# A change to a kernel

A Trainium2 kernel in raw Bass. Each change is traced through the code before it is run; then its result is given, and at the end why.

## The inputs

From the reference program:

~~~python
D_MODEL = 1024
BATCH = 1
SEQ = 256
DEPTH = 2
HEAD_DIM = 64
BLOCK_Q = 128
ROPE_THETA = 10000.0
LN_EPS = 1e-5
N_SB_HEADS = D_MODEL // (2 * HEAD_DIM)
N_DSA_HEADS = D_MODEL // (2 * HEAD_DIM)
N_IDX_HEADS = 4
IDX_DIM = 64
DSA_TOPK_MAX = 256
N_DIFF_HEADS = D_MODEL // (2 * HEAD_DIM)
DIFF_DIM = HEAD_DIM
D_FF = ((-(-8 * D_MODEL // 3)) + 255) // 256 * 256
SB_W = N_SB_HEADS * HEAD_DIM
DSA_W = N_DSA_HEADS * HEAD_DIM
EVEN_SPLITS = (SB_W, SB_W, SB_W, DSA_W, HEAD_DIM, HEAD_DIM, N_IDX_HEADS * IDX_DIM, IDX_DIM, N_IDX_HEADS)
EVEN_IN = sum(EVEN_SPLITS)
EVEN_OUT = SB_W + DSA_W
DIFF_W = N_DIFF_HEADS * 2 * DIFF_DIM
N_EVEN = (DEPTH + 1) // 2
N_ODD = DEPTH // 2
ALPHA = (2 * DEPTH) ** 0.25
BETA = (8 * DEPTH) ** -0.25
F32 = jnp.float32
DEPTH_2 = 1
N_META = 16
HGRN_HEADS = 8
HGRN_EXPAND = 128
HGRN_FDIM = HGRN_HEADS * HGRN_EXPAND
HGRN_VDIM = D_MODEL
HGRN_HEAD_V = HGRN_VDIM // HGRN_HEADS
CONV_DIM = D_MODEL
CONV_WIDTH = 3
D_FF_2 = 2816
FFN_CONV_WIDTH = 3
def setup_inputs(seed=0):
    out = dict(first_inputs(seed))
    for name, value in second_inputs(seed + 1).items():
        if name != "x":
            out[name + "_2"] = value
    return out
def setup_inputs(seed=0):
    import zlib
    import numpy as np
    out = dict(_drawn_inputs(seed))
    spreads = {}
    factors = {'lam_q1': 187.456,
     'lam_k1': 36.576,
     'lam_q2': 8.0,
     'lam_k2': 8.0,
     'subln_g': 8.0,
     'lb_param_2': 8.0,
     'attn_norm_w_2': 2.86,
     'hgrn_norm_w_2': 31.603,
     'ffn_norm_w_2': 13.736,
     'ffn_conv_b_2': 20.764,
     'final_norm_w_2': 21.499}
    for name, (base, spread) in spreads.items():
        noise = np.random.default_rng([zlib.crc32(name.encode()), seed]).standard_normal(out[name].shape)
        drawn = base * np.exp(spread * noise) if base else spread * noise
        out[name] = jnp.asarray(drawn.astype(out[name].dtype))
    for name, factor in factors.items():
        out[name] = (out[name] * factor).astype(out[name].dtype)
    return out
~~~

## The kernel

This version passes the check below. Parts that the changes do not touch are left out, as marked.

~~~python
# ... lines 1 to 3 stand in the diff
from concourse import mybir
F32 = mybir.dt.float32
F32R = mybir.dt.float32r
U32 = mybir.dt.uint32
I32 = mybir.dt.int32
ACT = mybir.ActivationFunctionType
ALU = mybir.AluOpType
D = 1024
S = 256
NK = 8
NFF = 22
NMETA = 16
ALPHA = 4 ** 0.25
LN_EPS = 1e-5
EPS2 = 1e-6
LAMBDA_INIT = 0.8 - 0.6 * math.exp(-0.3)
# ... lines 20 to 38 stand in the diff
    COL[_n] = NCOL
    NCOL += _w
CST = {"ident": 0, "negu": 128, "causal": 256, "quad": 384, "inv": 512, "sgn": 513, "one": 514, "eps1": 515,
# ... lines 42 to 44 left out
class Prog:
    def __init__(self, nc):
# ... lines 47 to 49 left out
        self.sem = {e: nc.alloc_semaphore("s_" + e) for e in self.q}
# ... lines 51 to 53 left out
        self.now = 0
        self.due = []
        self.nseq = 0
    def _waits(self, eng, w):
# ... lines 58 to 67 left out
        for key, val in need.items():
            if self.seen[eng].get(key, 0) < val:
                self.seen[eng][key] = val
                sem = self.sem[key] if key in self.sem else self.dsem[key]
                self.q[eng].append(lambda e, s=sem, v=val: e.wait_ge(s, v))
    def put(self, eng, fn, w=None, sig=True):
        self._waits(eng, w)
        if not sig:
            self.q[eng].append(fn)
            return None
        self.cnt[eng] += 1
        self.q[eng].append(lambda e, f=fn, s=self.sem[eng]: f(e).then_inc(s, 1))
        return (eng, self.cnt[eng])
    def dma(self, eng, key, pairs, w=None):
        if key not in self.dsem:
            self.dsem[key] = self.nc.alloc_semaphore("d_" + key)
            self.dcnt[key] = 0
        prev = (key, self.dcnt[key]) if self.dcnt[key] else None
        self._waits(eng, [w, prev])
        for out, in_ in pairs:
            self.dcnt[key] += 16
            self.q[eng].append(lambda e, o=out, i=in_, s=self.dsem[key]: e.dma_start(o, i).then_inc(s, 16))
        return (key, self.dcnt[key])
    def act(self, out, in_, func, w=None, **kw):
        return self.put("act", lambda e: e.activation(out, in_, func, **kw), w)
    def cp(self, eng, out, in_, w=None):
        return self.put(eng, lambda e: e.tensor_copy(out, in_), w)
    def tt(self, eng, out, a, b, op, w=None):
        return self.put(eng, lambda e: e.tensor_tensor(out, a, b, op), w)
    def ts(self, eng, out, a, s1, s2, op0, op1, w=None):
        return self.put(eng, lambda e: e.tensor_scalar(out, a, s1, s2, op0, op1), w)
    def ts1(self, eng, out, a, s1, op0, w=None):
        return self.put(eng, lambda e: e.tensor_scalar(out, a, s1, None, op0), w)
    def stt(self, out, a, s, b, op0, op1, w=None):
        return self.put("dve", lambda e: e.scalar_tensor_tensor(out, a, s, b, op0, op1), w)
    def mm(self, out, lhsT, rhs, start, stop, w=None, sig=False):
        return self.put("pe", lambda e: e.matmul(out, lhsT, rhs, start=start, stop=stop, skip_group_check=True), w, sig)
    def tr(self, out, in_, ident, w=None, sig=False):
        return self.put("pe", lambda e: e.transpose(out, in_, ident), w, sig)
    def later(self, ticks, fn, rank=0):
        self.nseq += 1
        self.due.append((self.now + ticks, rank, self.nseq, fn))
# ... lines 110 to 121 left out
class Weights:
    def __init__(self, P, plan, raw, whi, wlo, on_mod, on_modpe, force):
        self.P, self.plan, self.raw, self.whi, self.wlo = P, plan, raw, whi, wlo
        self.on_mod, self.on_modpe, self.force = on_mod, on_modpe, force
        self.loaded = {}
# ... lines 127 to 130 left out
        self.next_slab = 0
# ... lines 132 to 138 left out
        for _ in range(NRAW):
# ... lines 140 to 144 left out
    def _load(self):
# ... lines 146 to 149 left out
        slot = s % NRAW
        kind, src, _ = self.plan[s]
        dst = self.raw[slot][:, :]
        if len(src.shape) == 3:
            dst = dst.rearrange("p (a n) -> p a n", a=src.shape[1])
        self.loaded[s] = self.P.dma("sp", "raw%d" % slot, [(dst, src)], self.rawfree[slot])
        self.next_load += 1
    def free_raw(self, s, tok):
        self.rawfree[s % NRAW] = tok
        self._release(s)
    def _prep(self):
# ... lines 161 to 166 stand in the diff
            return
        if kind == "mod":
            self.rawfree[slot] = self.on_mod(self.raw[slot], info, self.loaded[s])
            self.next_slab += 1
# ... lines 171 to 173 left out
        src = self.raw[slot][:, self.half * 1024:(self.half + 1) * 1024]
        hi = self.whi[:, r * 1024:(r + 1) * 1024]
        lo = self.wlo[:, r * 1024:(r + 1) * 1024]
        ta = P.act(hi, src, ACT.Copy, [self.loaded[s], self.ringfree[r]])
        tl = P.tt("dve", lo, src, hi.bitcast(F32), ALU.subtract, [ta, self.loaded[s], self.ringfree[r]])
# ... lines 179 to 191 left out
    def pump(self, ahead):
        for _ in range(PACE):
            if self.next_slab >= len(self.plan) or self.next_slab not in self.loaded:
                return
            room = self.nprep < min(self.ndone + RING, self.ntake + ahead)
            mod = self.plan[self.next_slab][0] in ("mod", "modpe") and self.nprep < self.ntake + ahead + 1
# ... lines 198 to 207 stand in the diff
        r = u % RING
        return self.whi[:, r * 1024:(r + 1) * 1024], self.wlo[:, r * 1024:(r + 1) * 1024], self.ready.pop(u)
    def done(self, tok):
        u = self.ndone
        self.ringfree[u % RING] = tok
        self.ndone += 1
        if u in self.keep:
            s = self.keep.pop(u)
            self.rawfree[s % NRAW].append(tok)
            self._release(s)
def program(nc, ar, out):
    P = Prog(nc)
    pos = [16512]
    def place(name, shape, dt=F32, at=None):
        n = 4
        for d in shape[1:]:
            n *= d
        n = (n + 31) // 32 * 32
        if at is None:
            off = pos[0]
            pos[0] += n
        else:
            off = at[0]
            at[0] += n
            assert at[0] <= at[1], (name, at)
        return nc.alloc_sbuf_tensor_at(name, shape, dt, offset=off)
    whi = place("whi", [128, RING * 1024], F32R)
    wlo = place("wlo", [128, RING * 1024], F32R)
    raw = [place("raw%d" % i, [128, 2048]) for i in range(NRAW)]
    hhi = place("hhi", [128, NK, 272], F32R)
    hlo = place("hlo", [128, NK, 272], F32R)
    abase = pos[0]
    ahi = place("ahi", [128, NFF, S], F32R)
    tail1 = [abase + 8 * 1024, abase + NFF * 1024]
    abase = pos[0]
    alo = place("alo", [128, NFF, S], F32R)
    tail2 = [abase + 8 * 1024, abase + NFF * 1024]
    x = place("x", [128, 2, D])
    xn = place("xn", [128, 2, D])
    ytmp = place("ytmp", [128, 2, 512])
    hw = place("hw", [128, NK, 128])
    gate = place("gate", [128, D])
    rowgb = place("rowgb", [128, 2, D])
    rowg, rowb = rowgb[:, 0, :], rowgb[:, 1, :]
    mbase = pos[0]
# ... lines 253 to 259 stand in the diff
    cos = place("cos", [128, S])
    sin = place("sin", [128, S])
    ones = place("ones", [128, 128])
# ... lines 263 to 266 left out
    smal = place("smal", [128, 64])
    bank = [nc.alloc_psum_tensor("bank%d" % i, [128, 512], F32) for i in range(8)]
    bfree = [None] * 8
    ident = cst[:, 0:128]
    def col(name, i=0, n=1):
        return cols[:, COL[name] + i:COL[name] + i + n]
    def ccol(name):
        return cst[:, CST[name]:CST[name] + 1]
    plan = []
    def mod_slabs(vec, kind="mod"):
        l, v = divmod(vec, 6)
        return [(kind, ar["w_mod"][l, kk * 256:(kk + 1) * 256, v * D:(v + 1) * D].rearrange("(a p) n -> p a n", p=128),
                 (vec, kk)) for kk in range(4)]
# ... lines 280 to 282 left out
    def rows(w, nk, kind="split"):
        return [(kind, w[kk * 256:(kk + 1) * 256, :].rearrange("(a p) n -> p a n", p=128), None)
                for kk in range(nk // 2)]
    def mix(a, b):
        out_ = []
        for i, s in enumerate(a):
            out_.append(s)
            out_ += b[i * len(b) // len(a):(i + 1) * len(b) // len(a)]
# ... lines 291 to 301 stand in the diff
    plan += mix(tiles("wt_odd", 12)[:-2], later_mods[NMF:]) + tiles("wt_odd", 12)[-2:] + rows(ar["w_out_odd"][0], 8)
    plan += tiles("wt_ff", 22, 1)[:4] + mix(tiles("wt_ff", 22, 1)[4:-3], mod_slabs(6 + GF)) + tiles("wt_ff", 22, 1)[-3:] + rows(ar["w_down"][1], 22)
    plan += tiles("wt_in2", 36) + rows(ar["w_out_2"][0], 8, "keep")
    plan += tiles("wt_up2", 22) + rows(ar["w_down_2"][0], 22)
    mod_state = {"n": 0, "accfree": [None, None], "acc": {}, "owner": [None, None]}
    csil = smal[:, 0:8]
    crep = place("crep", [128, NK, 32])
    tcrep = [None]
# ... lines 310 to 312 left out
        vec, kk = info
# ... lines 314 to 335 left out
    MODB = 3
    sb = {"next": 0, "n": 3}
    def ring_bank():
        if sb.get("extra"):
            return sb["extra"].pop(0)
        sb["next"] = (sb["next"] + 1) % sb["n"]
# ... lines 342 to 351 stand in the diff
            return
        while any(wt[1] == info for wt in waiting):
            direct(*waiting.pop(0))
    waiting = []
    def direct(slab, info, tload, freed):
        vec, kk = info
        t = None
        for a in range(2):
            k = 2 * kk + a
            for j in range(4):
                t = P.mm(bank[MODB][32 * j:32 * j + 32, 0:256], crep[:, k, :], slab[:, a * D + 256 * j:a * D + 256 * j + 256],
                         k == 0, k == 7, [tload, tcrep[0], bfree[MODB]], sig=(a == 1 and j == 3))
# ... lines 364 to 374 stand in the diff
        tk = None
        for j in range(4):
# ... lines 377 to 402 stand in the diff
        vec = bias_order.pop(0)
        i = len(bias_order) % 2
        l, v = divmod(vec, 6)
        bias[vec] = i, P.dma("pool", "brow%d" % i, [(brow[i][0:128:32, :], ar["b_mod"][l, v * D:(v + 1) * D].rearrange("(j n) -> j n", j=4))],
                             [mod_state.get(("browfree", i)), tbrow])
    def mod_row(vec, bk, tk):
        l, v = divmod(vec, 6)
        if vec not in bias:
            load_bias()
        i, tb = bias.pop(vec)
        one = 0.0 if v in (SHM, SHF) else 1.0
        g = P.stt(brow[i][:, :], bank[bk][:, 0:256], one, brow[i][:, :], ALU.add, ALU.add, [tk, tb])
        bfree[bk] = g
        growt[vec] = P.dma("pool", "grow%d" % i, [(grow[l, v].rearrange("(j n) -> j n", j=4), brow[i][0:128:32, :])], g)
        mod_state["browfree", i] = growt[vec]
        load_bias()
    growt = {}
    bias = {}
# ... lines 421 to 424 left out
    def poll_mods(*vecs):
        for vec in vecs:
            P.later(1, lambda v=vec: mod_when(v))
# ... lines 428 to 537 stand in the diff
        o = bank[b][:, 0:n1 - n0]
        t = None
        for k in range(NK):
            ks = slice(k * 128, (k + 1) * 128)
            w = [tw, bfree[b], htok[k]]
            P.mm(o, hi[:, ks], hhi[:, k, n0:n1], k == 0, False, w)
            P.mm(o, hi[:, ks], hlo[:, k, n0:n1], False, False)
            t = P.mm(o, lo[:, ks], hhi[:, k, n0:n1], False, k == NK - 1, sig=(k == NK - 1))
        W.done(t)
        return b, t
    def out_product(nk, atok, banks, done, extra=None, between=()):
        kept = []
        side = {}
# ... lines 551 to 574 left out
        for T, c, n in pieces[:started]:
# ... lines 576 to 581 left out
        for i, (T, c, n) in enumerate(pieces):
# ... lines 583 to 593 left out
        cs = slice(c, c + n)
# ... lines 595 to 599 left out
    def when(names, fn):
        if held & set(names):
            P.later(1, lambda: when(names, fn))
        else:
            fn()
    def hold(*names):
        assert not held & set(names)
        held.update(names)
    def release(*names):
        for n in names:
            held.remove(n)
    def await_(name):
        while name in held:
# ... lines 613 to 618 left out
    def split(k, src, w, free=None, n=S):
        ta = P.act(ahi[:, k, 0:n], src, ACT.Copy, [w, free])
# ... lines 621 to 628 left out
        sw, cs = rb["b"][i]
        ps = bank[b]
        fr = rb["free"][i]
        ta = [P.act(sw[32 * j:32 * j + 32, :], ps[32 * (j ^ 1):32 * (j ^ 1) + 32, 0:S], ACT.Copy, [tok, fr]) for j in range(4)]
        tc = P.tt("dve", cs[:, :], ps[:, 0:S], cos[:, :], ALU.mult, [ta, tok, fr, ttab])
        bfree[b] = tc
        tp = P.tt("pool", sw[:, :], sw[:, :], sin[:, :], ALU.mult, [ta, ttab])
# ... lines 636 to 649 left out
    vd = place("vd", [128, 2, 64], at=A1)
# ... lines 651 to 653 left out
    svf = place("svf", [128, S], at=A2)
    zbuf = [[place("z%s%d" % (n, i), [128, 384], at=A2 if i else A3) for n in ("a", "e", "l")] for i in range(2)]
    wbuf = [place("zw%d" % i, [128, 384], at=A3) for i in range(2)]
    sc = [place("sc0", [128, 128], at=A3), place("sc1", [128, 256], at=A3)]
    madd = [place("madd0", [128, 128], at=A3), place("madd1", [128, 256], at=A3)]
    mx = place("mx", [128, 2, 8], at=A3)
    wi = place("wi", [128, 2, 4], at=A3)
# ... lines 661 to 664 left out
    ztf = svf
    free = {}
    res = {}
    o0 = [None] * 8
    def put_res(*key):
# ... lines 670 to 697 stand in the diff
        kt = (K1, K2)
        for T in range(2):
            n = 128 * (T + 1)
            t = None
            for h in range(4):
                bk = 4 + 2 * T + h % 2
# ... lines 704 to 710 left out
        tl = None
# ... lines 712 to 725 left out
        for T in range(2):
# ... lines 727 to 732 left out
        for T in range(2):
# ... lines 734 to 737 left out
        for T in range(2):
# ... lines 739 to 745 left out
    def topk_mask():
        for T in range(2):
            t = P.ts("dve", sc[T][:, :], sc[T][:, :], TAKEN, -NEG, ALU.is_equal, ALU.mult, [res["sc", T]])
            dg = slice(T * 128, (T + 1) * 128)
            t2 = P.stt(madd[T][:, dg], sc[T][:, dg], NEG, cst[:, CST["causal"]:CST["causal"] + 128], ALU.add, ALU.add, [t, tcst])
# ... lines 751 to 757 stand in the diff
        d2 = diag2(tile_)
        return P.put("pool", lambda e: e.affine_select(out=d2, in_=d2, pattern=[[0, 2], [1, 128]], compare_op=ALU.is_gt, fill=0.0,
# ... lines 760 to 821 left out
    def take_o(k, t):
        o = bank[7][:, 0:256]
        ta = P.act(ahi[:, k, :], o, ACT.Copy, [t])
        tl = P.tt("dve", alo[:, k, :], o, ahi[:, k, :].bitcast(F32), ALU.subtract, [ta])
        bfree[7] = tl
        o0[k] = [ta, tl]
# ... lines 828 to 840 stand in the diff
        b, t = gemm(0, S, ht)
        await_("svf")
        hold("svf")
        ta = P.act(svf[:, :], bank[b][:, 0:S], ACT.Copy, [t, free["svf"]])
        bfree[b] = res["svf"] = ta
        P.later(1, lambda f=sb_pair(p): when(["b6"], f))
        P.tick()
    SP2 = ((0, 128), (128, 384))
    def softmax_rows(bk, add, s_, m_, l_, t, fr, r0=0):
        tm = [None, None]
        for T in range(2):
# ... lines 852 to 858 left out
        bfree[bk] = tm
        for T in range(2):
# ... lines 861 to 924 left out
    nst = {"off": 0, "x": [tx, tx], "xnfree": [None, None], "yfree": [None, None], "yi": 0, "rowfree": None, "hwfree": None}
    hrow = hw[:, :, :].rearrange("p k n -> p (k n)")
    HALF = (slice(0, 512), slice(512, 1024))
    PIECES = [(0, 256), (256, 256), (512, 256), (768, 256)]
    def keep_busy(n, b):
        for _ in range(n):
# ... lines 931 to 936 left out
        ta = P.act(o, bank[b][:, 0:n].rearrange("p (k n) -> p k n", k=m), ACT.Copy, [tp])
        return T, k, m, b, tp, ta
    def low(T, k, m, b, tp, ta):
        cs = slice(nst["off"] + T * 128, nst["off"] + T * 128 + 128)
        tl = P.tt("dve", hlo[:, k:k + m, cs], bank[b][:, 0:m * 128].rearrange("p (k n) -> p k n", k=m),
                  hhi[:, k:k + m, cs].bitcast(F32), ALU.subtract, [tp, ta])
        bfree[b] = [ta, tl]
# ... lines 944 to 946 left out
        s_ = stat[:, T, 0:3:2, :] if T == 0 else stat[:, T, :, :]
        ta = P.put("dve", lambda e: e.bn_aggr(mv[:, T, :], s_), ts_)
# ... lines 949 to 952 left out
    def standard(T, cs, t):
        return P.act(xn[:, T, cs], x[:, T, cs], ACT.Identity, [t, nst["xnfree"][T]], scale=rstd[:, T:T + 1], bias=rstd[:, 6 + T:7 + T])
    def residual_ln(nk, atok, banks, first_half):
        st = {0: [], 1: []}
        tr_ = {0: [], 1: []}
        late = []
# ... lines 959 to 971 left out
        def done(T, c, n, src, b, t):
            i = nst["yi"] = 1 - nst["yi"]
            cs = slice(c, c + n)
            ty = P.tt("dve", ytmp[:, i, 0:n], src, gate[:, cs], ALU.mult, [t, gatet[0], nst["yfree"][i]])
            bfree[b] = gatefree[0] = ty
            run()
            t = P.tt("pool" if (T, c) == (0, 0) else "dve", x[:, T, cs], x[:, T, cs], ytmp[:, i, 0:n], ALU.add, [ty, nst["x"][T]])
            nst["yfree"][i] = t
            tr_[T].append(t)
            late.append(lambda: stats(T, c, n, t))
# ... lines 982 to 985 left out
    def layer_norm(nk, atok, banks, trb, which, gvec, R, vsc, vsh):
# ... lines 987 to 1005 left out
        hold_ = {}
# ... lines 1007 to 1011 left out
        ta, tp, tr_ = residual_ln(nk, atok, banks, first_half)
        keep_busy(WARM[0], trb[3])
        r1 = xn[:, 1, :]
        h1, L1 = {}, {}
# ... lines 1016 to 1029 left out
        t_nmr = neg_mean(1, ta, tp)
# ... lines 1031 to 1047 left out
        low(*L01)
        low(*L1[2])
        low(*L1[3])
# ... lines 1051 to 1067 stand in the diff
        r_, q = rstd[:, T:T + 1], sqs[:, T, :]
        if T == 1:
            P.tt("dve", q[:, 0:1], q[:, 0:1], q[:, 2:3], ALU.add, [tq[0], tq[1]])
# ... lines 1071 to 1079 left out
        hold_ = {}
# ... lines 1081 to 1086 left out
        ta, tp, tr_ = residual_ln(nk, atok, banks, first_half)
# ... lines 1088 to 1091 left out
        t1, q1, L1, L0 = [], [], [], []
# ... lines 1093 to 1126 left out
    def residual_rms(nk, atok, banks, trb, rown, trn, extra=None, between=()):
# ... lines 1128 to 1133 left out
        def done(T, c, n, src, b, t):
            t = P.tt("dve", x[:, T, c:c + n], src, x[:, T, c:c + n], ALU.add, [t, nst["x"][T]])
            bfree[b] = t
            i = len(tq[T])
            tx_[T].append(t)
            tq[T].append(square(T, (0, 2, 3, 1)[i] if T else i, c, n, t))
            if T == 1 and i == 0:
                nst["tp0"] = rinv(0, tq[0])
            if T == 1 and i == 1:
                for cc in (0, 512):
                    t = norm(0, cc, 512, nst["tp0"])
                    if trb is None:
                        store(0, cc, 512, t)
                    else:
                        L0.append(turn(0, cc, 512, xn[:, 0, :], trb[cc // 512], t))
            if T == 1 and i == 2 and trb:
                low(*L0[0])
                low(*L0[1])
        out_product(nk, atok, banks, done, extra, between)
        nst["x"] = [tx_[0], tx_[1]]
        tp = rinv(1, tq[1])
# ... lines 1155 to 1160 left out
        L1 = []
# ... lines 1162 to 1170 left out
        at = list(rest)
        hb = [place("hb%d%d" % (l, i), [128, S], at=at) for i in range(3)]
        sg = [place("sg%d%d" % (l, i), [128, S], at=at) for i in range(2)]
# ... lines 1174 to 1213 left out
    free, res = {}, {}
    o1 = [None] * 8
    causal = cst[:, CST["causal"]:CST["causal"] + 128]
    t1 = P.cp("pool", cmask[:, 0:128], causal, [tcst])
    t2 = P.put("pool", lambda e: e.memset(cmask[:, 128:256], 0.0))
    tmask = [t1, t2, P.cp("pool", cmask[:, 256:384], causal, [tcst])]
    def diff_head(h):
# ... lines 1221 to 1230 left out
        def scores():
            tm = []
            for c in range(2):
                r_ = slice(64 * c, 64 * c + 64)
                bk = 4 + c
# ... lines 1236 to 1240 left out
            free["qk", i] = t
            release(("qk", i))
            P.later(DL[1], lambda: weights_(tm))
# ... lines 1244 to 1250 stand in the diff
                t0 = P.ts1("dve", p0[:, a:e_], p0[:, a:e_], l_[:, 0, T:T + 1], ALU.mult, [t, tm[0][T]])
                t1 = P.stt(p0[:, a:e_], p1[:, a:e_], l_[:, 1, T:T + 1], p0[:, a:e_], ALU.mult, ALU.add, [t0, tm[1][T]])
            res["a", i] = t1
# ... lines 1254 to 1262 left out
        def values():
# ... lines 1264 to 1272 left out
            tp = P.tt("pool", ss[i][:, :], ss[i][:, :], mh, ALU.pow, [ts_, tcst])
            tn = [P.act(on[i][:, T, :], o[:, T * 128:(T + 1) * 128], ACT.Copy, [tp, tq[T]], scale=ss[i][:, T:T + 1]) for T in range(2)]
            bfree[7] = tn
            res["on", i] = tn
            P.later(DL[4], finish, DL[6])
        def finish():
            for T in range(2):
# ... lines 1280 to 1287 stand in the diff
    for h in range(8):
        i = h % 2
        b, t = gemm(0, S, ht)
# ... lines 1291 to 1301 left out
        bfree[b] = res["vf"]
# ... lines 1303 to 1306 left out
    at = [rest[1] - 6144, rest[1]]
# ... lines 1308 to 1332 left out
    ta = P.act(hhi[:, :, 0:16], hwm[:, :, :], ACT.Copy, [nst["hwm"], ("pe", P.cnt["pe"])])
# ... lines 1334 to 1340 left out
    Kb, Qb, Fb = two("Kb", [128, 272], A1), two("Qb", [128, 272], A1), two("Fb", [128, 272], A1)
    FL = two("FL", [128, 272], A1)
# ... lines 1343 to 1349 left out
    AC = two("AC", [128, 2, 64], A2)
    AA = two("AA", [128, 2, 128], A3)
    AX = two("AX", [128, 128], A3)
    AM = two("AM", [16, 256], A3)
    AMM = two("AMM", [16, 16], A3)
# ... lines 1355 to 1361 left out
    tz = [P.put("pool", lambda e, o=o: e.memset(o, v)) for o, v in
          [(AA[0][:, :, :], 0.0), (AA[1][:, :, :], 0.0), (AC[0][:, :, :], 0.0), (AC[1][:, :, :], 0.0),
           (AMM[0][:, :], 0.0), (AMM[1][:, :], 0.0)] for v in [0.0]]
    tz.append(P.put("pool", lambda e: e.memset(ss3[:, :], 1.0)))
    free, res = {}, {}
    o2 = [None] * 8
    def hgrn(h):
        i = h % 2
        K, Q, F, L, V = Kb[i], Qb[i], Fb[i], FL[i], Vb[i]
# ... lines 1371 to 1460 left out
        def values():
            o = bank[6]
            A, X, M = AA[i], AX[i], AM[i]
# ... lines 1464 to 1516 left out
    for h in range(8):
        i = h % 2
        b, t = gemm(0, 272, ht)
        await_(("KQF", i))
        hold(("KQF", i))
# ... lines 1522 to 1528 stand in the diff
        b, t = gemm(0, 272, ht)
        j, sg_, ta = sigm(b, t, 272)
        res["Q", i] = P.tt("dve", Qb[i][:, :], bank[b][:, 0:272], sg_, ALU.mult, [ta, kf])
# ... lines 1532 to 1640 left out
    P._waits("sp", end)
# ... lines 1642 to 1667 left out
def _layout(I):
# ... lines 1669 to 1683 left out
    A["wt_up2"] = _tile(I["w_up_2"][0], ff)
    A["ln_rows"] = np.ascontiguousarray(np.stack([np.stack([I[n + "_g"][l], I[n + "_b"][l]]) for l in range(2) for n in ("ln_mix", "ln_ffn")]))
    for nm in ("w_mod", "b_mod", "w_out_even", "w_out_odd", "w_down", "w_out_2", "w_down_2",
# ... lines 1687 to 1692 stand in the diff
         "lb": fm(I["lb_param_2"]), "anw": fm(I["attn_norm_w_2"]), "hnw": fm(I["hgrn_norm_w_2"]),
         "conv": fm(I["conv_w_2"]), "fnw": fm(I["ffn_norm_w_2"]), "fconv": fm(I["ffn_conv_w_2"]), "fcb": fm(I["ffn_conv_b_2"])}
    lam = np.zeros((128, 4), f32)
# ... lines 1696 to 1701 stand in the diff
    K = np.zeros((128, NCST), f32)
    p = r(128)
    K[:, 0:128] = np.eye(128)
# ... lines 1705 to 1731 left out
~~~

## The check

Each version is built for the chip and then run in the instruction-level simulator with its race detector on. The run must end, and the outputs must be finite and agree with the reference within bounds. A version can fail by a data race, a semaphore race, a deadlock, NaN or inf, wrong values, a read of memory that it has not written, or a refusal by the build. The simulator fills memory that was never written with NaN and refuses most reads of bytes that still belong to an earlier tile.

## Change 1, to the kernel above

~~~diff
--- before.py
+++ after.py
@@ -1,3 +1,4 @@
+import itertools
 import math
 import numpy as np
 import concourse.bass as bass
@@ -20,19 +21,30 @@
 RING = 6
 PACE = 2
 DS = (1, 0, 0, 2, 1, 0, 0, 0)
-EV = (1, 1)
+LATE = (0, 2, 0, 0, 3, 1, 2, 2, 0, 2, 0, 0)
 STARTED = 2
-HD = (2, 1, 0, 0)
-NMF = 4
+HD = (2, 2, 0, 0)
+NMF = 5
 MW = 4
-DL = (1, 0, 2, 1, 1, -1, 0, 0)
+DL = (1, 0, 2, 1, 1, -1, 1, 0)
 WARM = (0, 0, 0)
+FIRST = 4
+ROT = 1
+ROT2 = 3
+NPU = 2
+MT = 2
+SV = 12
+RD = ((3, 2), (2, 3), (3, 2))
+PR = (0, 0)
+ZT = 2
+IX = 2
+XF = 4
 NRAW = 4
 NEG = -1e30
 FAR = -1e38
 TAKEN = -3e38
 _COLS = [("c", 8), ("bmod", 16), ("subln", 1), ("lam", 4), ("lb", 16), ("anw", 8), ("hnw", 1), ("conv", 24), ("fnw", 8),
-         ("fconv", 66), ("fcb", 22)]
+         ("fconv", 66), ("fcb", 22), ("fourth", 1), ("inv", 1), ("sgn", 1)]
 COL = {}
 NCOL = 0
 for _n, _w in _COLS:
@@ -161,6 +173,10 @@
         P, s = self.P, self.next_slab
         kind, _, info = self.plan[s]
         slot = s % NRAW
+        if kind == "cols":
+            self.next_slab += 1
+            self.free_raw(s, info(self.raw[slot], self.loaded[s]))
+            return
         if kind == "modpe":
             self.next_slab += 1
             self.on_modpe(self.raw[slot], info, self.loaded[s], lambda tok: self.free_raw(s, tok))
@@ -198,10 +214,11 @@
             if not room and not mod:
                 return
             self._prep()
-    def take(self):
+    def take(self, pump=True):
         u = self.ntake
         self.ntake += 1
-        self.pump(RING - 1)
+        if pump:
+            self.pump(RING - 1)
         while u not in self.ready:
             self.force()
             self.pump(RING - 1)
@@ -253,7 +270,6 @@
     macc2 = place("macc2", [128, 2, D])
     macc = [macc2[:, i, :] for i in range(2)]
     brow = [place("brow%d" % i, [128, 256]) for i in range(2)]
-    mrow = brow[0]
     cols = place("cols", [128, NCOL])
     cst = place("cst", [128, NCST])
     mcol = place("mcol", [128, 16])
@@ -291,11 +307,15 @@
         return out_
     SHM, SCM, GM, SHF, SCF, GF = range(6)
     DIRECT = (SCM, SHM, GM, SCF, SHF)
-    for v in DIRECT[:2]:
-        plan += mod_slabs(v, "modpe")
     te, we = tiles("wt_even", 10), rows(ar["w_out_even"][0], 8)
     late = [s for v in DIRECT[2:] for s in mod_slabs(v, "modpe")]
-    plan += te[:EV[0]] + mix(te[EV[0]:] + we[:EV[1]], late) + we[EV[1]:]
+    first = [("cols", ar["w_mod_cols"][k].rearrange("p (a n) -> p a n", a=8), lambda slab, t, k=k: mod_col(k, slab, t)) for k in range(NK)]
+    plan += [first[0], te[0], first[1], te[1]] + first[2:]
+    te = te[2:]
+    for s_, n in zip(te + we, LATE):
+        plan += [s_] + late[:n]
+        late = late[n:]
+    assert not late
     later_mods = [s for v in (6 + GM, 6 + SCF, 6 + SHF) for s in mod_slabs(v)]
     plan += tiles("wt_ff", 22, 0)[:4] + mix(tiles("wt_ff", 22, 0)[4:], [s for v in (GF, 6 + SCM, 6 + SHM) for s in mod_slabs(v)])
     plan += mix(rows(ar["w_down"][0], 22)[:-2], later_mods[:NMF]) + rows(ar["w_down"][0], 22)[-2:]
@@ -342,10 +362,7 @@
         return sb["next"]
     def on_modpe(slab, info, tload, freed):
         waiting.append((slab, info, tload, freed))
-        if mod_state.get("now"):
-            force()
-        else:
-            P.later(2, lambda: force(info))
+        P.later(MT, lambda: force(info))
     def force(info=None):
         if info is None:
             direct(*waiting.pop(0))
@@ -364,11 +381,7 @@
         freed(t)
         if kk == 3:
             pending_mod.remove(vec)
-            mod_finish(vec, MODB, t)
-            if mod_state.get("now"):
-                mod_cols()
-            elif "cols" in mod_state:
-                P.later(1, lambda: mod_cols() if "cols" in mod_state else None)
+            mod_row(vec, MODB, t)
     def mod_rows(vec):
         b, t = modready.pop(vec)
         bk = ring_bank()
@@ -377,26 +390,23 @@
             tk = P.mm(bank[bk][32 * j:32 * j + 32, 0:256], ones[:, 0:32], macc[b][:, 256 * j:256 * j + 256], True, True,
                       [t, bfree[bk], mod_state["ones"]], sig=(j == 3))
         mod_state["accfree"][b] = tk
-        mod_finish(vec, bk, tk)
-    def mod_finish(vec, bk, tk):
-        if vec not in (SCM, SHM):
-            mod_row(vec, bk, tk)
-        else:
-            bfree[bk] = ta = P.act(mrow[:, :], bank[bk][:, 0:256], ACT.Copy, [tk, mod_state.get("mrowfree"), tbrow])
-            mod_state["cols"] = (vec, ta)
-    def mod_cols():
-        vec, ta = mod_state.pop("cols")
-        bk = ring_bank()
-        ps = bank[bk]
-        tk = None
-        for b in range(2):
-            tk = P.tr(ps[:, b * 128:(b + 1) * 128], mrow[:, b * 128:(b + 1) * 128], ident, [ta, bfree[bk], tcst], sig=(b == 1))
-        mod_state["mrowfree"] = tk
-        src = ps[:, 0:256].rearrange("p (b j r) -> p j b r", b=2, j=4)[:, :, :, 0]
-        dst = mcol[:, vec * 8:vec * 8 + 8].rearrange("p (j b) -> p j b", j=4)
-        bias = col("bmod", vec * 8, 8).rearrange("p (j b) -> p j b", j=4)
-        one = 1.0 if vec % 6 in (SCM, SCF) else 0.0
-        bfree[bk] = mcolt[vec] = P.stt(dst, src, one, bias, ALU.add, ALU.add, [tk, tcols])
+        mod_row(vec, bk, tk)
+    def mod_col(k, slab, tload):
+        bk = 5 + k % 2
+        t = None
+        for i in range(2):
+            for j in range(4):
+                kk = 2 * j + i
+                t = P.mm(bank[bk][32 * j:32 * j + 32, 0:256], crep[:, kk, :], slab[:, kk * 256:(kk + 1) * 256], i == 0, i == 1,
+                         [tload, tcrep[0], bfree[bk]], sig=(kk == 7))
+        ta = P.act(mcs[k % 2][:, :], bank[bk][:, 0:256], ACT.Copy, [t, mod_state.get(("mcs", k % 2))])
+        def turn_():
+            for v in range(2):
+                tk = P.mm(bank[bk][:, 256 + v:257 + v], mcs[k % 2][:, v * 128:(v + 1) * 128], col("fourth"), True, True, [ta, tcols], sig=(v == 1))
+            mod_state["mcs", k % 2] = tk
+            bfree[bk] = mcolt[k] = P.tt("dve", mcol[:, k:16:8], bank[bk][:, 256:258], col("bmod", 0, 16)[:, k:16:8], ALU.add, [tk, tbmod[0]])
+        mod_state["turn"] = turn_
+        return t
     def load_bias():
         if not bias_order:
             return
@@ -428,110 +438,161 @@
     def mod_when(vec, n=0):
         if vec not in pending_mod:
             return
-        if n < MW or "cols" in mod_state:
+        if n < MW:
             P.later(1, lambda: mod_when(vec, n + (vec in modready)))
             return
         pending_mod.remove(vec)
         mod_rows(vec)
-        if "cols" in mod_state:
-            P.later(1, lambda: mod_cols() if "cols" in mod_state else None)
     def need_mod(vec):
-        if "cols" in mod_state:
-            mod_cols()
+        while vec in pending_mod and vec in DIRECT:
+            force()
         if vec in pending_mod:
             pending_mod.remove(vec)
             mod_rows(vec)
-            if "cols" in mod_state:
-                mod_cols()
-    pending_mod = set(range(12))
+    pending_mod = set(range(2, 12))
     held = set()
     grow = nc.dram_tensor("mod_rows", (2, 6, D), F32).ap()
     mcolt = {}
+    tbmod = [None]
     gatefree = [None]
     gatet = [None]
     rest = [pos[0], 229344]
-    tcols = P.dma("sp", "cols", [(cols[:, :], ar["cols"])])
-    tcst = P.dma("sp", "cst", [(cst[:, :], ar["cst"])])
     posi = place("posi", [128, S], I32, at=[tail2[0], tail2[1]])
     tp = P.dma("sp", "posi", [(posi[:, :], ar["positions"][0].partition_broadcast(128))])
+    tcols = P.dma("act", "cols", [(cols[:, :], ar["cols"])])
+    xT = place("xT", [128, NK, S], at=[tail1[0], tail1[1]])
+    txT = [P.dma("act", "xT", [(xT[:, 0:XF, :], ar["xT"][:, 0:XF, :])])] * XF
+    W = Weights(P, plan, raw, whi, wlo, on_mod, on_modpe, force)
     tbrow = [P.put("pool", lambda e, i=i: e.memset(brow[i][:, :], 0.0)) for i in range(2)]
-    W = Weights(P, plan, raw, whi, wlo, on_mod, on_modpe, force)
-    xT = place("xT", [128, NK, S], at=[tail1[0], tail1[1]])
-    txT0 = P.dma("sp", "xT", [(xT[:, :, :], ar["xT"])])
-    mod_state["ones"] = P.put("dve", lambda e: e.memset(ones[:, :], 1.0))
+    mod_state["ones"] = P.put("pool", lambda e: e.memset(ones[:, :], 1.0))
     tcsil[0] = P.act(csil, col("c", 0, 8), ACT.Silu, [tcols])
+    tbmod[0] = P.ts1("dve", col("bmod", 8, 8), col("bmod", 8, 8), 1.0, ALU.add, [tcols])
     tcrep[0] = P.cp("dve", crep[:, :, :], csil.unsqueeze(2).to_broadcast([128, NK, 32]), [tcsil[0]])
+    load_bias()
+    load_bias()
+    mcs = [place("mcs%d" % i, [128, 256], at=[tail2[0] + 5120 + 1024 * i, tail2[1]]) for i in range(2)]
     ang = place("ang", [128, 2, S], at=[tail2[0] + 1024, tail2[1]])
     nn = place("nn", [128, 2, S], at=[tail2[0] + 3072, tail2[1]])
-    t = P.cp("dve", ang[:, 0, :], posi[:, :], [tp])
-    t = P.ts1("dve", ang[:, 0, :], ang[:, 0, :], ccol("inv"), ALU.mult, [t, tcst])
-    magic = 1.5 * 2 ** 23
-    parts = []
-    rem = 2 * math.pi
-    for i in range(4):
-        if i < 3:
-            e = math.floor(math.log2(rem))
-            p_ = math.floor(rem / 2.0 ** (e - 11)) * 2.0 ** (e - 11)
+    ttab = []
+    def rotary_tables():
+        t = P.cp("dve", ang[:, 0, :], posi[:, :], [tp])
+        t = P.ts1("dve", ang[:, 0, :], ang[:, 0, :], col("inv"), ALU.mult, [t, tcols])
+        magic = 1.5 * 2 ** 23
+        parts = []
+        rem = 2 * math.pi
+        for i in range(4):
+            if i < 3:
+                e = math.floor(math.log2(rem))
+                p_ = math.floor(rem / 2.0 ** (e - 11)) * 2.0 ** (e - 11)
+            else:
+                p_ = float(np.float32(rem))
+            parts.append(p_)
+            rem -= p_
+        t = P.ts1("dve", nn[:, 0, :], ang[:, 0, :], 1 / (2 * math.pi * 1024), ALU.mult, [t])
+        t = P.ts("dve", nn[:, 0, :], nn[:, 0, :], magic, -magic, ALU.add, ALU.add, [t])
+        for p_ in parts:
+            t = P.stt(ang[:, 0, :], nn[:, 0, :], -p_ * 1024, ang[:, 0, :], ALU.mult, ALU.add, [t])
+        yield
+        t = P.cp("dve", ang[:, 1, :], ang[:, 0, :], [t])
+        ta = P.ts1("dve", nn[:, 0, :], ang[:, 0, :], 1 / (2 * math.pi), ALU.mult, [t])
+        t = P.ts("dve", nn[:, 1, :], ang[:, 1, :], 1 / (2 * math.pi), 0.25, ALU.mult, ALU.add, [t])
+        t = P.ts("dve", nn[:, :, :], nn[:, :, :], magic, -magic, ALU.add, ALU.add, [t, ta])
+        yield
+        for p_ in parts:
+            t = P.stt(ang[:, :, :], nn[:, :, :], -p_, ang[:, :, :], ALU.mult, ALU.add, [t])
+            if p_ == parts[1]:
+                yield
+        yield
+        t = P.ts1("dve", ang[:, 1, :], ang[:, 1, :], math.pi / 2, ALU.add, [t])
+        lim = float(np.nextafter(np.float32(math.pi), np.float32(0)))
+        t = P.ts("dve", ang[:, :, :], ang[:, :, :], lim, -lim, ALU.min, ALU.max, [t])
+        tsin = P.act(sin[:, :], ang[:, 0, :], ACT.Sin, [t])
+        tcos = P.act(cos[:, :], ang[:, 1, :], ACT.Sin, [t])
+        P.put("act", lambda e: e.preload_act_table_set("natural_log_exp_and_others"), sig=False)
+        tsin = P.ts1("pool", sin[:, :], sin[:, :], col("sgn"), ALU.mult, [tsin, tcols])
+        ttab.extend([tsin, tcos])
+    nlam, sgl, prod = smal[:, 8:9], smal[:, 9:10], smal[:, 10:12]
+    lb0, lb1, lbm, lbo = smal[:, 16:24], smal[:, 24:32], smal[:, 32:40], smal[:, 40:48]
+    small = {}
+    def small_vectors():
+        lamc = col("lam", 0, 4).rearrange("p (a b) -> p a b", b=2)
+        t = P.tt("dve", prod, lamc[:, :, 0], lamc[:, :, 1], ALU.mult, [tcols])
+        t = P.mm(bank[4][:, 0:2], ones[:, :], prod, True, True, [t, mod_state["ones"]], sig=True)
+        bfree[4] = t = P.act(prod, bank[4][:, 0:2], ACT.Exp, [t])
+        t = P.tt("dve", nlam, prod[:, 1:2], prod[:, 0:1], ALU.subtract, [t])
+        yield
+        small["lam"] = P.ts1("dve", nlam, nlam, -LAMBDA_INIT, ALU.add, [t])
+        small["sg"] = P.ts1("dve", sgl, col("subln"), 1.0 - LAMBDA_INIT, ALU.mult, [tcols])
+        t = P.tt("dve", lbm, col("lb", 0, 8), col("lb", 8, 8), ALU.max, [tcols])
+        t0 = P.tt("dve", lb0, col("lb", 0, 8), lbm, ALU.subtract, [t])
+        t1 = P.tt("dve", lb1, col("lb", 8, 8), lbm, ALU.subtract, [t])
+        yield
+        t0 = P.act(lb0, lb0, ACT.Exp, [t0])
+        t1 = P.act(lb1, lb1, ACT.Exp, [t1])
+        t = P.tt("dve", lb1, lb1, lb0, ALU.add, [t0, t1])
+        t = P.put("dve", lambda e: e.reciprocal(lb1, lb1), [t])
+        t = P.tt("dve", lb0, lb0, lb1, ALU.mult, [t])
+        small["lb"] = [t, P.ts("dve", lbo, lb0, -1.0, 1.0, ALU.mult, ALU.add, [t])]
+    side = rotary_tables()
+    for _ in range(ROT):
+        next(side)
+    W._prep()
+    mod_state.pop("turn")()
+    units = []
+    ubank = [1, 2, 0, 7]
+    ht, first_done = [], []
+    def high(k, us):
+        ks = slice(k * 128, (k + 1) * 128)
+        for i in us:
+            hi, lo, tw = units[i]
+            o = bank[ubank[i]][:, 0:S]
+            P.mm(o, hi[:, ks], hhi[:, k, 0:S], k == 0, False, [tw, ht[k][0]])
+            P.mm(o, lo[:, ks], hhi[:, k, 0:S], False, False)
+    for k in range(NK):
+        if k == NK - 1:
+            for _ in range(PR[0]):
+                W._prep()
+        sh, sc = mcol[:, k:k + 1], mcol[:, 8 + k:9 + k]
+        t = P.ts("dve", xT[:, k, :], xT[:, k, :], sc, sh, ALU.mult, ALU.add, [txT[k], mcolt[k]])
+        ta = P.act(hhi[:, k, 0:S], xT[:, k, :], ACT.Copy, [t])
+        tl = P.tt("dve", hlo[:, k, 0:S], xT[:, k, :], hhi[:, k, 0:S].bitcast(F32), ALU.subtract, [ta, t])
+        ht.append([ta, tl])
+        if k == 0:
+            for _ in range(ROT2):
+                next(side)
+            W._prep()
+            W._prep()
         else:
-            p_ = float(np.float32(rem))
-        parts.append(p_)
-        rem -= p_
-    t = P.ts1("dve", nn[:, 0, :], ang[:, 0, :], 1 / (2 * math.pi * 1024), ALU.mult, [t])
-    t = P.ts("dve", nn[:, 0, :], nn[:, 0, :], magic, -magic, ALU.add, ALU.add, [t])
-    for p_ in parts:
-        t = P.stt(ang[:, 0, :], nn[:, 0, :], -p_ * 1024, ang[:, 0, :], ALU.mult, ALU.add, [t])
-    t = P.cp("dve", ang[:, 1, :], ang[:, 0, :], [t])
-    ta = P.ts1("dve", nn[:, 0, :], ang[:, 0, :], 1 / (2 * math.pi), ALU.mult, [t])
-    t = P.ts("dve", nn[:, 1, :], ang[:, 1, :], 1 / (2 * math.pi), 0.25, ALU.mult, ALU.add, [t])
-    t = P.ts("dve", nn[:, :, :], nn[:, :, :], magic, -magic, ALU.add, ALU.add, [t, ta])
-    for p_ in parts:
-        t = P.stt(ang[:, :, :], nn[:, :, :], -p_, ang[:, :, :], ALU.mult, ALU.add, [t])
-    t = P.ts1("dve", ang[:, 1, :], ang[:, 1, :], math.pi / 2, ALU.add, [t])
-    lim = float(np.nextafter(np.float32(math.pi), np.float32(0)))
-    t = P.ts("dve", ang[:, :, :], ang[:, :, :], lim, -lim, ALU.min, ALU.max, [t])
-    tsin = P.act(sin[:, :], ang[:, 0, :], ACT.Sin, [t])
-    tcos = P.act(cos[:, :], ang[:, 1, :], ACT.Sin, [t])
-    tsin = P.ts1("pool", sin[:, :], sin[:, :], ccol("sgn"), ALU.mult, [tsin, tcst])
-    ttab = [tsin, tcos]
-    mod_state["now"] = True
-    for _ in range(4):
-        W._prep()
-    P.put("act", lambda e: e.preload_act_table_set("natural_log_exp_and_others"), sig=False)
-    nlam, sgl, prod = smal[:, 8:9], smal[:, 9:10], smal[:, 10:12]
-    lamc = col("lam", 0, 4).rearrange("p (a b) -> p a b", b=2)
-    t = P.tt("dve", prod, lamc[:, :, 0], lamc[:, :, 1], ALU.mult, [tcols])
-    t = P.mm(bank[6][:, 0:2], ones[:, :], prod, True, True, [t, mod_state["ones"]], sig=True)
-    bfree[6] = t = P.act(prod, bank[6][:, 0:2], ACT.Exp, [t])
-    t = P.tt("dve", nlam, prod[:, 1:2], prod[:, 0:1], ALU.subtract, [t])
-    tlam = P.ts1("dve", nlam, nlam, -LAMBDA_INIT, ALU.add, [t])
-    tsg = P.ts1("dve", sgl, col("subln"), 1.0 - LAMBDA_INIT, ALU.mult, [tcols])
-    lb0, lb1, lbm, lbo = smal[:, 16:24], smal[:, 24:32], smal[:, 32:40], smal[:, 40:48]
-    t = P.tt("dve", lbm, col("lb", 0, 8), col("lb", 8, 8), ALU.max, [tcols])
-    t0 = P.tt("dve", lb0, col("lb", 0, 8), lbm, ALU.subtract, [t])
-    t1 = P.tt("dve", lb1, col("lb", 8, 8), lbm, ALU.subtract, [t])
-    t0 = P.act(lb0, lb0, ACT.Exp, [t0])
-    t1 = P.act(lb1, lb1, ACT.Exp, [t1])
-    t = P.tt("dve", lb1, lb1, lb0, ALU.add, [t0, t1])
-    t = P.put("dve", lambda e: e.reciprocal(lb1, lb1), [t])
-    t = P.tt("dve", lb0, lb0, lb1, ALU.mult, [t])
-    tlb = [t, P.ts("dve", lbo, lb0, -1.0, 1.0, ALU.mult, ALU.add, [t])]
-    for k in range(NK):
-        sc = mcol[:, SCM * 8 + k:SCM * 8 + k + 1]
-        txT = P.act(xT[:, k, :], xT[:, k, :], ACT.Copy, [txT0, mcolt[SCM]], scale=sc)
-    for _ in range(4):
-        W._prep()
-    mod_state["now"] = False
-    mod_state["browfree", 0] = mod_state["mrowfree"]
-    load_bias()
-    load_bias()
-    ht = []
-    for k in range(NK):
-        sh = mcol[:, SHM * 8 + k:SHM * 8 + k + 1]
-        ta = P.act(hhi[:, k, 0:S], xT[:, k, :], ACT.Identity, [txT, mcolt[SHM]], bias=sh)
-        tl = P.stt(hlo[:, k, 0:S], xT[:, k, :], sh, hhi[:, k, 0:S].bitcast(F32), ALU.add, ALU.subtract, [ta])
-        ht.append([ta, tl])
-        if k % 2:
-            W.pump((k + 1) // 2)
+            next(side, None)
+        if k == NK - 1:
+            for _ in range(PR[1]):
+                W._prep()
+        if k < NK - 1:
+            W._prep()
+            if k + XF < NK:
+                txT.append(P.dma("sp", "xT%d" % (k % 3), [(xT[:, k + XF, :], ar["xT"][:, k + XF, :])]))
+            if k == 3:
+                tcst = P.dma("sp", "cst", [(cst[:, :], ar["cst"])])
+        if k == 0:
+            units += [W.take(False) for _ in range(2)]
+            high(0, (0, 1))
+            W._prep()
+            W._prep()
+            units += [W.take(False) for _ in range(2)]
+            mod_state.pop("turn")()
+            high(0, (2, 3))
+        else:
+            high(k, range(4))
+            if k < NK - 1:
+                mod_state.pop("turn")()
+        ks = slice(k * 128, (k + 1) * 128)
+        for i, (hi, lo, tw) in enumerate(units):
+            o = bank[ubank[i]][:, 0:S]
+            t = P.mm(o, hi[:, ks], hlo[:, k, 0:S], False, k == NK - 1, tl, sig=(k == NK - 1))
+            if k == NK - 1:
+                first_done.append((ubank[i], t))
+                W.done(t)
+    sb["extra"] = [4]
     def gemm(n0, n1, htok):
         b = ring_bank()
         hi, lo, tw = W.take()
@@ -670,28 +731,39 @@
         def f(t):
             res[key] = t
         return f
-    b, t = gemm(0, S, ht)
+    def next_unit():
+        if not first_done:
+            return gemm(0, S, ht)
+        if len(first_done) == NPU:
+            W.pump(RING - 1)
+        return first_done.pop(0)
     def k_ready(t):
         res["K1"] = t
         res["K2"] = P.dma("pool", "K2", [(K2[0:64, :], K1[64:128, :]), (K2[64:128, :], K1[0:64, :])], t)
+    b, t = next_unit()
     rope(rb, b, t, K1[:, :], None, k_ready)
     P.tick()
-    b, t = gemm(0, S, ht)
+    b, t = next_unit()
     tz = P.act(ztf[:, :], bank[b][:, 0:S], ACT.Copy, [t])
     bfree[b] = tz
     P.tick()
-    for T in range(2):
-        t = P.tr(bank[6][:, T * 128:(T + 1) * 128], ztf[:, T * 128:(T + 1) * 128], ident, [tz, bfree[6]], sig=(T == 1))
-    free["svf"] = t
-    src = bank[6][:, 0:256].rearrange("p (t n) -> p t n", t=2)
-    t1 = P.cp("dve", vd[:, :, :], src[:, :, 0:64], [t])
-    t2 = P.ts1("dve", wi[:, :, :], src[:, :, 64:68], 0.0625, ALU.mult, [t])
-    bfree[6] = t2
-    res["vd"], res["wi"] = t1, t2
+    hold("svf")
+    def turn_values():
+        for T in range(2):
+            t = P.tr(bank[6][:, T * 128:(T + 1) * 128], ztf[:, T * 128:(T + 1) * 128], ident, [tz, bfree[6], tcst], sig=(T == 1))
+        free["svf"] = t
+        release("svf")
+        src = bank[6][:, 0:256].rearrange("p (t n) -> p t n", t=2)
+        t1 = P.cp("dve", vd[:, :, :], src[:, :, 0:64], [t])
+        t2 = P.ts1("dve", wi[:, :, :], src[:, :, 64:68], 0.0625, ALU.mult, [t])
+        bfree[6] = t2
+        res["vd"], res["wi"] = t1, t2
+    P.later(ZT, turn_values)
     for i in range(2):
-        b, t = gemm(0, S, ht)
+        b, t = next_unit()
         rope(rb, b, t, qix[i][:, :], None, put_res("qix", i))
         P.tick()
+    P.later(SV, lambda: list(small_vectors()))
     IDX = [("z", 0), ("z", 1), "o", "b6"]
     def idx_scores():
         hold(*IDX)
@@ -751,7 +823,7 @@
             if T == 1:
                 t2 = P.ts1("dve", madd[T][:, 0:128], sc[T][:, 0:128], NEG, ALU.add, [t, t2])
             res["madd", T] = t2
-    P.later(3, lambda: when(IDX, idx_scores))
+    P.later(IX, lambda: when(IDX, idx_scores))
     def diag2(tile_):
         return tile_[:, :].rearrange("p (a n) -> p a n", a=3)[:, 0:3:2, :]
     def past_only(tile_, w):
@@ -828,13 +900,13 @@
     negones = place("negones", [128, 128], at=A3)
     tnegones = P.put("pool", lambda e: e.memset(negones[:, :], -1.0))
     for p in range(4):
-        b, t = gemm(0, S, ht)
+        b, t = next_unit()
         await_(("sqk", p % 2))
         hold(("sqk", p % 2))
         ta = P.act(sq[p % 2][:, :], bank[b][:, 0:S], ACT.Copy, [t, free.get(("sqk", p % 2))], scale=0.125)
         bfree[b] = res["sq", p] = ta
         P.tick()
-        b, t = gemm(0, S, ht)
+        b, t = next_unit()
         ta = P.act(sk[p % 2][:, :], bank[b][:, 0:S], ACT.Copy, [t, free.get(("sqk", p % 2))])
         bfree[b] = res["sk", p] = ta
         P.tick()
@@ -1051,17 +1123,21 @@
         nst["hwfree"] = L01[4]
         nst["Rfree"] = [("dve", P.cnt["dve"]), nst["fpool"]]
         nst["fence"] = [(e, P.cnt[e]) for e in ("pe", "act", "dve")] + [nst["fpool"]]
-        def residual():
-            tg = hold_["alpha"]
-            tn = [standard(1, cs, [t_nmr, tr_[1], L1[3][4]]) for cs in HALF]
-            t = P.tt("pool", x[:, 0, :], xn[:, 0, :], rowg, ALU.mult, [hold_["tn"], tr_[0], tg])
-            t0 = P.tt("pool", x[:, 0, :], x[:, 0, :], rowb, ALU.add, [t])
-            t = P.tt("pool", x[:, 1, :], xn[:, 1, :], rowg, ALU.mult, [tn])
-            t1 = P.tt("pool", x[:, 1, :], x[:, 1, :], rowb, ALU.add, [t])
-            nst["x"] = [t0, t1]
-            nst["rowfree"] = [t0, t1]
-            nst["xnfree"] = [t0, [t1, L1[3][4]]]
-        residual()
+        r_done = {0: [], 1: []}
+        def residual(T, cs):
+            tn = hold_["tn"] if T == 0 else [standard(1, cs, [t_nmr, tr_[1], L1[3][4]])]
+            t = P.tt("pool", x[:, T, cs], xn[:, T, cs], rowg[:, cs], ALU.mult, [tn, tr_[T], hold_["alpha"]])
+            r_done[T].append(P.tt("pool", x[:, T, cs], x[:, T, cs], rowb[:, cs], ALU.add, [t]))
+            if T == 1 and len(r_done[1]) == 2:
+                nst["x"] = [r_done[0], r_done[1]]
+                nst["rowfree"] = [r_done[0], r_done[1]]
+                nst["xnfree"] = [r_done[0], [r_done[1], L1[3][4]]]
+        nst["x"] = nst["rowfree"] = None
+        for i, (T, cs) in enumerate([(T, cs) for T in range(2) for cs in HALF]):
+            if RD[which][0] < 0:
+                residual(T, cs)
+            else:
+                P.later(RD[which][0] + i * RD[which][1], lambda T=T, cs=cs: residual(T, cs), -1)
     def square(T, i, c, n, t):
         return P.act(xn[:, T, c:c + n], x[:, T, c:c + n], ACT.Square, [t, nst["xnfree"][T]], scale=1 / 32, accum_out=sqs[:, T, i:i + 1])
     def rinv(T, tq):
@@ -1244,7 +1320,7 @@
         def weights_(tm):
             l_ = ll[i]
             t = P.put("dve", lambda e: e.reciprocal(l_[:, :, :], l_[:, :, :]), tm)
-            t = P.ts1("dve", l_[:, 1, :], l_[:, 1, :], nlam, ALU.mult, [t, tlam])
+            t = P.ts1("dve", l_[:, 1, :], l_[:, 1, :], nlam, ALU.mult, [t, small["lam"]])
             p0, p1 = pb[i]
             for T in range(2):
                 a, e_ = SP2[T]
@@ -1280,8 +1356,8 @@
                 t = P.tr(bank[7][:, T * 128:(T + 1) * 128], on[i][:, T, :], ident, [res["on", i], bfree[7]], sig=(T == 1))
             free["on", i] = t
             ps = bank[7][:, 0:256]
-            ta = P.act(ahi[:, h, :], ps, ACT.Copy, [t, tsg], scale=sgl)
-            tl = P.stt(alo[:, h, :], ps, sgl, ahi[:, h, :].bitcast(F32), ALU.mult, ALU.subtract, [ta, tsg])
+            ta = P.act(ahi[:, h, :], ps, ACT.Copy, [t, small["sg"]], scale=sgl)
+            tl = P.stt(alo[:, h, :], ps, sgl, ahi[:, h, :].bitcast(F32), ALU.mult, ALU.subtract, [ta, small["sg"]])
             bfree[7] = tl
             o1[h] = [ta, tl]
         return start
@@ -1522,7 +1598,7 @@
         kf = free.get(("KQF", i))
         tf = P.act(Fb[i][:, :], bank[b][:, 0:272], ACT.Sigmoid, [t, kf])
         bfree[b] = tf
-        tf = P.ts("dve", Fb[i][:, :], Fb[i][:, :], lbo[:, h:h + 1], lb0[:, h:h + 1], ALU.mult, ALU.add, [tf, tlb])
+        tf = P.ts("dve", Fb[i][:, :], Fb[i][:, :], lbo[:, h:h + 1], lb0[:, h:h + 1], ALU.mult, ALU.add, [tf, small["lb"]])
         res["F", i] = tf
         res["K", i] = P.ts("dve", Kb[i][:, :], Fb[i][:, :], -1.0, 1.0, ALU.mult, ALU.add, [tf, kf])
         P.tick()
@@ -1687,6 +1763,8 @@
                "attn_norm_w_2", "ffn_norm_w_2", "positions", "meta_tokens_2", "final_norm_w_2"):
         A[nm] = np.ascontiguousarray(I[nm])
     A["x"] = np.ascontiguousarray(I["x"][0])
+    m0 = I["w_mod"][0][:, :2 * D].reshape(8, 128, 2, 8, 128).transpose(3, 1, 0, 2, 4)
+    A["w_mod_cols"] = np.ascontiguousarray(m0.reshape(8, 128, 2048))
     A["xT"] = np.ascontiguousarray(I["x"][0].T.reshape(8, 128, 256).transpose(1, 0, 2))
     fm = lambda a: np.asarray(a, f32).reshape(-1, 128).T
     C = {"c": fm(I["c"]), "bmod": fm(I["b_mod"][0, :2 * D]), "subln": fm(I["subln_g"]),
@@ -1696,6 +1774,9 @@
     for i, nm in enumerate(("lam_q1", "lam_k1", "lam_q2", "lam_k2")):
         lam[:64, i] = I[nm][0]
     C["lam"] = lam
+    C["inv"] = (10000.0 ** (-2.0 * (r(128)[:, None] % 32) / 64)).astype(f32)
+    C["sgn"] = np.where(r(128)[:, None] % 64 < 32, -1, 1).astype(f32)
+    C["fourth"] = (r(128)[:, None] % 32 == 0).astype(f32)
     A["cols"] = np.ascontiguousarray(np.concatenate([C[n] for n, _ in _COLS], 1))
     mt = I["meta_tokens_2"][14:16].reshape(2, 4, 256).transpose(1, 0, 2)
     A["meta_rows"] = np.ascontiguousarray(np.tile(mt, (1, 16, 1)).reshape(128, 256))
~~~

### Trace

1. Hunks in order.
- Constants: `LATE`, `NMF = 5`, `HD`, `DL`, `ROT`, `SV`, `RD`, `XF`; `_COLS` gains `fourth`, `inv`, `sgn`.
- `_prep`: a "cols" slab kind. `take(pump=True)`.
- `mrow` removed. The plan opens with eight `w_mod_cols` slabs among the `wt_even` tiles, then follows `LATE`.
- `force`, `mod_finish`, `mod_cols` go; `mod_col` uses banks 5/6, `mcs`, `mcol`.
- `pending_mod` is 2..11; `need_mod` drains by `force`.
- Startup: `cols` and half of `xT` on the ACT queue, `cst` later on SP, rotary tables as a generator, small vectors deferred onto bank 4, first four units in banks 1, 2, 0, 7.
- `next_unit`, `turn_values`, `SV`, `IX` timings; `residual` split in four.
- `small[...]` tokens; host layout.

2. Plan counts. EVEN_IN is 1536+512+128+256+64+4 = 2500 columns, so 20 units in 10 slabs. `te[2:]` leaves 8, plus 4 slabs of `we` is 12, the length of `LATE`. Its sum is 2+3+1+2+2+2 = 12, and `late` holds 3 vectors of 4 slabs. `assert not late` holds.

3. Startup prep order. Slabs: col0, te0, col1, te1, col2..col7. The first `_prep` takes col0. At k=0 two `_prep` make units 0 and 1, one takes col1, two more make units 2 and 3. At k=1 col2 is taken; at k=6, col7. At k=7 none. Each `take(False)` finds its unit ready, and each `turn` is popped before the next `mod_col` sets it. NRAW=4 slabs load at construction and each freed slab calls `_release`; its body is left out, but it precedes by four slabs the one needed.

4. `mod_col` arithmetic. `transpose(3,1,0,2,4)` gives [k, p, kk, v, n], so `slab[:, kk*256:...]` is contraction block kk with both vectors. Quadrant j sums kk = 2j and 2j+1, started at i == 0 and accumulated at i == 1. Does the interleaving of four groups in one bank clear bits? The Trainium skill's PSUM page says a first matmul clears the bank only on the quadrants written; the four j are distinct quadrants. Then `fourth` is 1 at p = 0, 32, 64, 96, so the second matmul adds four quadrant rows into a column. For v=1 the start flag clears bits, not the data of column 256. Values are right; `tbmod` adds 1 to columns 8..15, the scale half, and `mcol[:, k:16:8]` is columns k and 8+k.

5. Ordering in `mod_col`. The matmul for k+2 waits `bfree[bk]`, set by turn k's DVE add; that add waits tk, which waits the ACT copy. `mcs` reuse waits `mod_state["mcs", ..]`. `tcsil` and `tcrep` come before the first `_prep`. Memory: `mcs` lies at tail2+5120..7168, after posi (0..1024), ang (..3072), nn (..5120), within 14 KiB.

6. First units. `high` starts each bank at k == 0 and the `hlo` product stops at k == 7. Banks 1, 2, 0, 7 have no earlier writer in the printed startup; the mod columns use 5 and 6. `ht[k][0]` and `tl` are waited. `xT`: k 0..3 wait ("xT",16); DMAs for 4..7 use keys xT0, xT1, xT2, xT0, and the last waits for the former xT0 by `prev`. Each is appended before its own k.

7. Rotary generator. Four yields: one `next`, three at k=0, and k=1 finishes and fills `ttab`. `rope` is emitted after the loop, so `ttab` holds both tokens. `inv` and `sgn` now come from `cols` under `tcols`; `_layout` supplies `C["inv"]`, `C["sgn"]`, `C["fourth"]`, each [128,1]. `r` has no definition between these lines and `p = r(128)`, so it is defined above.

8. `cst` arrives late, at k=3. `turn_values` waits `tcst` before using `ident`, and PE then keeps it in program order; mask users on the other engines name `tcst` where printed. Every wait names a token emitted earlier, so queue order yields no cycle.

9. `svf`: `hold("svf")` stands until `turn_values`. It is due two ticks after the z unit, that is tick 4; idx is due at tick 6, so `vd` and `wi` exist. The p=0 `await_("svf")` passes.

10. `need_mod`: pops `waiting`. Could it be empty? The last modpe slabs stand before we[2], and units are prepared in plan order and ahead of their taking, so these slabs are likely prepared by then. `bfree[MODB]` orders `direct` against `mod_row`.

11. Bank 4. `sb["extra"] = [4]` gives it to the first `gemm` (sq, p=0), whose ACT copy sets `bfree[4]`. idx scores use 4 + 2T + h%2, also bank 4. Then `small_vectors` at tick 16 writes `bank[4][:, 0:2]` waiting only `[t, mod_state["ones"]]`, not `bfree[4]`. Is an earlier reader unordered? t is a DVE token just issued, and the skill gives the DVE as strict FIFO, so DVE readers issued before are finished, as are ACT readers whose results DVE already awaited. An ACT reader with no DVE follower, or scores still live at that tick, would not be covered. The bank-4 users at that tick (the stick-breaking stages) are in left-out lines, so this stays open.

12. `residual`. Emitted at ticks 3, 5, 7, 9 for RD (3,2); `nst["x"]`, `rowfree` and `xnfree` are set when the fourth piece ends. Each piece waits `tr_[T]` and `hold_["alpha"]`, and `standard` waits the transposes' L1[3][4]. The next `residual_ln` comes after a full set of gemm units, so the None values are replaced first. x is written after `standard` through its token.

13. Space: `cols` goes from 174 to 177 columns, 704 to 736 bytes after rounding; `place` overlays use tails. Small.

14. Weighing. Arithmetic, ordering and plan counts close. The riskiest new access is the unguarded bank 4 write in `small_vectors`; the DVE token t closes most of it, though not provably all. No certain fault was met, so a pass is the likelier forecast, with a race on bank 4 as the alternative.

Verdict before the run: it passes the check (chance of passing: 62 in 100).

### Result

The version failed with a data race.

~~~text
PsumBankConflict: PSUM bank conflict (core 0): PE WRITE(bank4) and the earlier Activation READ(bank4) both use PSUM bank 4, partitions 0-31, and nothing orders them: the earlier instruction is Activation instruction #101 and engine PE is only synchronized with Activation instructions through #99.
Prior Instruction I-9308 : ACT Activation wait:S[s_pe]>=64 out=[dt.float32@zw0_110_set:[[384, 128], [1, 384]]] in=[dt.float32@bank4_set:[[512, 128], [1, 384]], 0, 1, 0] func=ActivationFunctionType.Exp  update:S[s_act]++1
Current Instruction I-884 :  PE Matmult wait:S[s_dve]>=120 out=[dt.float32@bank4_set:[[512, 128], [1, 2]]] in=[dt.float32@smal_78_set+10:[[64, 128], [1, 2]], dt.float32@ones_73_set:[[128, 128], [1, 128]]] start_tensor_calc=True stop_tensor_calc=True tile_size=(128, 128) tile_position=(0, 0)  update:S[s_pe]++1
~~~

## Trying a fix

Step 11 named this access: I-884 is the unguarded `small_vectors` matmul, I-9308 the Exp read of `bank4` into `zw0`, #101 against #99. The repair needs an idle bank and its free token. `ring_bank()` supplies the bank and `bfree[bk]` its token; bank 4's scores may still be live, so `bfree[4]` alone might not suffice.

~~~diff
--- before.py
+++ after.py
@@ -518,6 +518,7 @@
         lamc = col("lam", 0, 4).rearrange("p (a b) -> p a b", b=2)
         t = P.tt("dve", prod, lamc[:, :, 0], lamc[:, :, 1], ALU.mult, [tcols])
-        t = P.mm(bank[4][:, 0:2], ones[:, :], prod, True, True, [t, mod_state["ones"]], sig=True)
-        bfree[4] = t = P.act(prod, bank[4][:, 0:2], ACT.Exp, [t])
+        bk = ring_bank()
+        t = P.mm(bank[bk][:, 0:2], ones[:, :], prod, True, True, [t, mod_state["ones"], bfree[bk]], sig=True)
+        bfree[bk] = t = P.act(prod, bank[bk][:, 0:2], ACT.Exp, [t])
         t = P.tt("dve", nlam, prod[:, 1:2], prod[:, 0:1], ALU.subtract, [t])
         yield
~~~

By tick 16 the extra bank 4 has been popped, so the call takes one of banks 0 to 2, whose `bfree` the unit loop sets before its tick. The matmul waits for that reader, and the next product waits for the Exp. The rotation shifts by one, as `mod_rows` also makes it do. A left-out line that counts on fixed ring banks, or a second fault behind this one, is the remaining risk; a pass is likelier. Chance of passing: 80 in 100.

The patched version passed the check.

The run confirms that the product, moved to a ring bank and waiting for `bfree[bk]`, races with nothing in the simulator; the patched version was not run on a chip. This cures the fault and keeps the deferral. It gives up only the fixed bank: the product now takes a turn in the ring. That bank 4's scores may still be live is a guess at left-out lines, which the run did not test.

## Why change 1 failed

The rule that decides the case is in the message: a PE write and an earlier Activation read of one PSUM bank need an order between them. Before the change the same unguarded form stood on `bank[6]` at startup, ahead of the attention stages; its position protected it.

A chip would be exposed too: the Trainium skill's PSUM page says that a TensorE write meeting a ScalarE read in one bank and quadrant raises `PSUM_COLLISION` and can corrupt the read.

The trace in hindsight. Step 11 reached the place, quoted the missing `bfree[4]` and left it open. Step 14 said "the DVE token t closes most of it", although step 11 had already named the readers that this token does not cover, and then called a pass likelier.

The printed code was enough to weigh it the other way. `prod` depends on `cols` alone, so its token need not follow an Activation reader of bank 4. `bk = 4 + 2 * T + h % 2` and `sb["extra"] = [4]` show that the bank is shared in this phase, and the `SV` delay takes the write out of startup and puts it among the attention stages.

Step 1 is wrong to say that `force` goes: the diff keeps `def force(info=None)`, and the new `need_mod` calls it. The patched version passed, so no second fault showed.

To carry over. When a block that writes a PSUM bank is moved from startup into a deferred callback, check that its first write is ordered after the bank's earlier accesses at the new place, for instance by a wait on that bank's own free token. A token from an unrelated DVE instruction orders only the Activation work that DVE had already awaited.
